# A change to a kernel

A Trainium2 kernel in Tile. Each change is traced through the code before it is run; then its result is given, and at the end why.

## The inputs

From the reference program:

~~~python
D_MODEL = 1024
BATCH = 1
SEQ = 512
DEPTH = 2
GRID_W = 64
CTX_LEN = 256
MLA_HEADS = 4
MLA_Q_RANK = 256
MLA_KV_RANK = 128
MLA_NOPE = 128
MLA_ROPE = 64
MLA_V = 128
MLA_SCALE = (MLA_NOPE + MLA_ROPE) ** -0.5
Q_BLOCK = 128
ROPE_BASE = 10000.0
ML_HEADS = 4
ML_DH = 64
ML_W = ML_HEADS * ML_DH
ML_CHUNK = 128
LRU_W = 256
LRU_BLOCKS = 4
LRU_BD = LRU_W // LRU_BLOCKS
CONV_W = 4
CONV_LEFT = 2
LRU_C = 8.0
D_FF = 4 * D_MODEL
EPS = 1e-6
MLA_IN = MLA_Q_RANK + MLA_KV_RANK + MLA_ROPE
ML_IN = 4 * ML_W + 4 * ML_HEADS
LRU_IN = 2 * LRU_W
D_IN = MLA_IN + ML_IN + LRU_IN
MIX_W = MLA_HEADS * MLA_V + ML_W + LRU_W
kernel_name = "hymba_style_mla_mlstm_rglru_diffusion_trunk"
_drawn_inputs = setup_inputs
def setup_inputs(seed: int = 0) -> dict:
    key = jax.random.key(seed)
    ks = jax.random.split(key, 24)
    L = DEPTH
    nrm = lambda k, shape, s: jax.random.normal(k, shape, jnp.float32) * s
    gk = jax.random.split(ks[11], 4)
    f_bias = jnp.linspace(3.0, 6.0, ML_HEADS, dtype=jnp.float32)
    ml_gate_bias = jnp.concatenate([
        nrm(gk[0], (L, ML_HEADS), 0.1),
        f_bias + nrm(gk[1], (L, ML_HEADS), 0.1),
        nrm(gk[2], (L, ML_HEADS), 0.1),
        f_bias + nrm(gk[3], (L, ML_HEADS), 0.1)], axis=-1)
    a0 = jax.random.uniform(ks[18], (L, 2, LRU_W), jnp.float32, minval=0.9, maxval=0.999)
    return {
        "x": nrm(ks[0], (BATCH, SEQ, D_MODEL), 1.0),
        "c": nrm(ks[1], (BATCH, D_MODEL), 1.0),
        "ctx": nrm(ks[2], (BATCH, CTX_LEN, D_MODEL), 1.0),
        "c_ctx": nrm(ks[3], (D_MODEL,), 1.0),
        "w_mod": nrm(ks[4], (L, D_MODEL, 6 * D_MODEL), 0.5 * D_MODEL ** -0.5),
        "b_mod": nrm(ks[5], (L, 6 * D_MODEL), 0.02),
        "w_in": nrm(ks[6], (L, D_MODEL, D_IN), D_MODEL ** -0.5),
        "mla_g_q": 1.0 + nrm(ks[7], (L, MLA_Q_RANK), 0.1),
        "mla_w_uq": nrm(ks[8], (L, MLA_Q_RANK, MLA_HEADS * (MLA_NOPE + MLA_ROPE)), MLA_Q_RANK ** -0.5),
        "mla_g_kv": 1.0 + nrm(ks[9], (L, MLA_KV_RANK), 0.1),
        "mla_w_ukv": nrm(ks[10], (L, MLA_KV_RANK, MLA_HEADS * (MLA_NOPE + MLA_V)), MLA_KV_RANK ** -0.5),
        "ml_gate_bias": ml_gate_bias,
        "lru_conv_w": nrm(ks[12], (L, CONV_W, LRU_W), CONV_W ** -0.5),
        "lru_conv_b": nrm(ks[13], (L, LRU_W), 0.02),
        "lru_w_a": nrm(ks[14], (L, 2, LRU_BLOCKS, LRU_BD, LRU_BD), LRU_BD ** -0.5),
        "lru_b_a": nrm(ks[15], (L, 2, LRU_W), 0.02),
        "lru_w_x": nrm(ks[16], (L, 2, LRU_BLOCKS, LRU_BD, LRU_BD), LRU_BD ** -0.5),
        "lru_b_x": nrm(ks[17], (L, 2, LRU_W), 0.02),
        "lru_lam": jnp.log(a0) - jnp.log1p(-a0),
        "w_out": nrm(ks[19], (L, MIX_W, D_MODEL), MIX_W ** -0.5),
        "w_ff1": nrm(ks[20], (L, D_MODEL, D_FF), D_MODEL ** -0.5),
        "w_ff2": nrm(ks[21], (L, D_FF, D_MODEL), D_FF ** -0.5),
        "final_g": 1.0 + nrm(ks[22], (D_MODEL,), 0.1),
    }
def setup_inputs(seed=0):
    import zlib
    import numpy as np
    out = dict(_drawn_inputs(seed))
    spreads = {}
    factors = {'mla_g_q': 8.0, 'mla_g_kv': 6.301, 'lru_conv_b': 4.437, 'lru_b_a': 31.519, 'lru_b_x': 8.0}
    for name, (base, spread) in spreads.items():
        noise = np.random.default_rng([zlib.crc32(name.encode()), seed]).standard_normal(out[name].shape)
        drawn = base * np.exp(spread * noise) if base else spread * noise
        out[name] = __import__('jax').numpy.asarray(drawn.astype(out[name].dtype))
    for name, factor in factors.items():
        out[name] = (out[name] * factor).astype(out[name].dtype)
    return out
~~~

## The kernel

This version passes the check below. Parts that the changes do not touch are left out, as marked.

~~~python
from contextlib import ExitStack
import numpy as np
import concourse.bass as bass
import concourse.tile as tile
from concourse import mybir
from concourse._compat import with_exitstack
F32 = mybir.dt.float32
F32R = mybir.dt.float32r
I32 = mybir.dt.int32
AF = mybir.ActivationFunctionType
OP = mybir.AluOpType
AX = mybir.AxisListType
PSUM = bass.MemoryType.PSUM
L = 2
D = 1024
NK = 8
SEQ = 512
CTX = 256
T = CTX + SEQ
NB = T // 128
NF = 32
FB = 4
NMR = 5
PACE = {"gates": (1.0, 0.79), "lru": (0.93, 0.86), "mod": (1.89, 0.0), "ml": (0.93, 1.21), "tail": (1.5, 1.5),
        "ybc": (3.0, 1.94), "att": (1.0, 0.85), "dot5": (6.0, 0.0), "dot": (7.44, 0.0), "steps": (1.2, 1.2), "pairs": (1.0, 1.0)}
MB = 1
EPS = 1e-6
H = 4
NOPE = 128
ROPE = 64
VD = 128
QR = 256
KVR = 128
SCALE = (NOPE + ROPE) ** -0.5
DH = 64
GRID_W = 64
NEG = -1e30
COL_CONVW, COL_CONVB, COL_BA, COL_BX = 0, 8, 10, 14
COL_GQ, COL_GKV, COL_GB, COL_BMOD = 18, 20, 21, 22
NCOL_L = 70
COL_FG = L * NCOL_L
COL_C = COL_FG + 8
NCOLS = COL_C + 16
CST_ID, CST_COS, CST_SIN, CST_MASK = 0, 128, 128 + SEQ, 128 + 2 * SEQ
NCST = 1408
BOTH = [(0, CTX), (CTX, T)]
LAT = [(CTX, T)]
HALVES = [(CTX, CTX + SEQ // 2), (CTX + SEQ // 2, T)]
PO = 1024 - T
@with_exitstack
def trunk_kernel(ctx, tc, ins, out, dbg=None):
    nc = tc.nc
    dma = nc.sync.dma_start
    act = nc.scalar.activation
    V = nc.vector
    mm = nc.tensor.matmul
    const = ctx.enter_context(tc.tile_pool(name="const", bufs=1))
    wp = ctx.enter_context(tc.tile_pool(name="wp", bufs=3))
    sl = ctx.enter_context(tc.tile_pool(name="sl", bufs=1))
    sp = ctx.enter_context(tc.tile_pool(name="sp", bufs=2))
    pp = ctx.enter_context(tc.tile_pool(name="pp", bufs=1, space=PSUM))
    dp = ctx.enter_context(tc.tile_pool(name="dp", bufs=1, space=bass.MemoryType.DRAM))
    gdma = nc.gpsimd.dma_start
    SLOTS = {"u": 16, "z": 16, "lx": 4, "ls": 4, "aw": 3}
    SB = 3120
    def slot(tag, name, dt=F32, shape=None):
        return view(sl.tile([128, SB // 4], dt, tag=tag, bufs=SLOTS[tag], name=name), shape)
    def view(t, shape):
        if shape is None:
            return t[:, :T]
        n = int(np.prod(shape))
        names = "abcd"[:len(shape)]
        return t[:, :n].rearrange(f"p ({' '.join(names)}) -> p {' '.join(names)}",
                                  **{c: v for c, v in zip(names[1:], shape[1:])})
    def ps2(name="p2"):
        return pp.tile([128, 1024], F32, tag="p2", bufs=3, name=name)
    def ps1(name="p1"):
        return pp.tile([128, 512], F32, tag="p1", bufs=2, name=name)
    def dump(key, ap):
        if dbg is not None and key in dbg:
            dma(dbg[key], ap)
    ident = const.tile([128, 128], F32, name="ident")
    dma(ident, ins["cst"][:, CST_ID:CST_ID + 128])
    cols = const.tile([128, NCOLS], F32, name="cols")
    dma(cols, ins["cols"])
    x = [const.tile([128, T], F32, name=f"x{k}") for k in range(NK)]
    cst = const.tile([128, NCST - 128], F32, name="cst")
    cosT, sinT = cst[:, 0:SEQ], cst[:, SEQ:2 * SEQ]
    mask = cst[:, 2 * SEQ:2 * SEQ + 256].rearrange("p (d t) -> p d t", d=2)
    lams = const.tile([128, L, 4], F32, name="lams")
    ones = const.tile([128, 1], F32, name="ones")
    nc.any.memset(ones, 1.0)
    nhalf = const.tile([128, 24], F32, name="nhalf")
    nc.any.memset(nhalf, -0.5)
    fold = const.tile([128, 2], F32, name="fold")
    V.reduce_sum(fold, ident.rearrange("p (j r) -> p r j", j=4)[:, 0:2], axis=AX.X)
    def col(l, c):
        return cols[:, l * NCOL_L + c:l * NCOL_L + c + 1]
    def run(g):
        for _ in g:
            pass
    def chain(*gens):
        for g in gens:
            yield from g
    def until(cond):
        while not cond():
            yield 0.3
    def slow(g, f):
        for c in g:
            yield f * c
    def weave(*gens):
        at = [[0.0, i, g] for i, g in enumerate(gens)]
        while any(e[2] is not filler for e in at):
            e = min(at)
            c = next(e[2], None)
            if c is None:
                at.remove(e)
            else:
                e[0] += c
                yield c
    def split_raw(src, shape, eng=None):
        raw = wp.tile(shape, F32, tag="raw", bufs=3, name="raw")
        dma(raw, src)
        hi = wp.tile(shape, F32R, tag="whi", name="whi")
        lo = wp.tile(shape, F32R, tag="wlo", name="wlo")
        nc.scalar.copy(hi, raw)
        (eng or V).tensor_tensor(lo, raw, hi.bitcast(F32), op=OP.subtract)
        return hi, lo
    def split_act(src, a, b, tag, name, shape=None, tag2=None):
        hi = slot(tag, name + "h", F32R, shape)
        lo = slot(tag2 or tag, name + "l", F32R, shape)
        h, w = (hi[:, a:b], lo[:, a:b]) if shape is None else (hi, lo)
        nc.scalar.copy(h, src)
        V.tensor_tensor(w, src, h.bitcast(F32), op=OP.subtract)
        return hi, lo
    PASSES = ((0, 0), (0, 1), (1, 0))
    def mm3(dst, w, r, first, last):
        for i, (a, b) in enumerate(PASSES):
            mm(dst, w[a], r[b], start=first and i == 0, stop=last and i == 2)
    def dense(ps, wk, rk, segs, M=128, po=PO):
        n = len(wk)
        for k in range(n):
            for i, (a, b) in enumerate(PASSES):
                for t0, t1 in segs:
                    mm(ps[:M, po + t0:po + t1], wk[k][a], rk[k][b][:, t0:t1],
                       start=(k == 0 and i == 0), stop=(k == n - 1 and i == 2))
            yield 1e-3 * (segs[-1][1] - segs[0][0]) * 1.3
    def rsqrt(v, n):
        y = sp.tile([128, 24], F32, tag="rsq", bufs=2, name="rsq")[:, :n]
        nc.gpsimd.tensor_tensor(y, v, nhalf[:, :n], op=OP.pow)
        return y
    class Norm:
        def __init__(self, segs, n, name):
            self.segs, self.n, self.name = segs, n, name
            self.acc = None
        def add(self, c, segs=None):
            a, e = (segs or self.segs)[0][0], (segs or self.segs)[-1][1]
            if self.acc is None:
                self.acc, self.has = slot("z", self.name + "acc"), set()
            if a not in self.has:
                self.has.add(a)
                act(self.acc[:, a:e], c[:, a:e], AF.Square)
            else:
                sq = slot("aw", self.name + "sq")
                act(sq[:, a:e], c[:, a:e], AF.Square)
                V.tensor_tensor(self.acc[:, a:e], self.acc[:, a:e], sq[:, a:e], op=OP.add)
        def columns(self, seg, out=None):
            a, e = seg
            nb = (e - a) // 128
            ps = ps1("nps")
            for i in range(nb):
                mm(ps[:, i:i + 1], self.acc[:, a + 128 * i:a + 128 * i + 128], ones, start=True, stop=True)
            v = sp.tile([128, 24], F32, tag="rsv", bufs=2, name="rsv")
            V.tensor_scalar(v[:, :nb], ps[:, :nb], 1.0 / self.n, EPS, op0=OP.mult, op1=OP.add)
            return ps, rsqrt(v[:, :nb], nb)
        def spread(self, seg, ps, y):
            for i in range((seg[1] - seg[0]) // 128):
                mm(ps[:, 128 * i:128 * i + 128], y[:, i:i + 1].to_broadcast([128, 128]), ident, start=True, stop=True)
            return ps[:, :seg[1] - seg[0]]
        def rinv(self, seg):
            return self.spread(seg, *self.columns(seg))
    cs = const.tile([128, NK, 32], F32, name="cs")
    nc.gpsimd.memset(cs, 0.0)
    act(cs[:, :, 0:2], cols[:, COL_C:COL_C + 16].rearrange("p (k r) -> p k r", r=2), AF.Silu)
    modv = [const.tile([128, 6, NK, 2], F32, name=f"mod{l}") for l in range(L)]
    def mod_vec(l, v, pace):
        ps = ps1("modp")
        for k in range(NK):
            w = wp.tile([128, D], F32, tag="raw", bufs=3, name="modw")
            dma(w, ins["w_mod"][k * 128:(k + 1) * 128, v * D:(v + 1) * D])
            for j in range(4):
                mm(ps[32 * j:32 * j + 32, :256], cs[:, k, :], w[:, 256 * j:256 * j + 256],
                   start=(k == 0), stop=(k == NK - 1))
            if k < NK - 1:
                yield pace
        st = sp.tile([128, 256], F32, tag="vw", bufs=2, name="modst")
        V.tensor_copy(st, ps[:, :256])
        pt = ps1("modt")
        for hh in range(2):
            nc.tensor.transpose(pt[:, 128 * hh:128 * hh + 128], st[:, 128 * hh:128 * hh + 128], ident)
        b0 = l * NCOL_L + COL_BMOD + v * NK
        for hh in range(2):
            o = modv[l][:, v].rearrange("p (j e) r -> p e j r", e=2)[:, hh]
            i0 = pt[:, 128 * hh:128 * hh + 128].rearrange("p (j r) -> p j r", j=4)[:, :, 0:2]
            i1 = cols[:, b0:b0 + NK].rearrange("p (j e) -> p e j", e=2)[:, hh].unsqueeze(2).to_broadcast([128, 4, 2])
            V.tensor_tensor(o, i0, i1, op=OP.add)
        if v in (1, 4):
            V.tensor_scalar(modv[l][:, v], modv[l][:, v], 1.0, None, op0=OP.add)
        yield pace
    def mod_rows(rows):
        for r in range(2):
            for i in range(2):
                rows.append(slot("z", "cb", shape=[512]))
        rows.append(slot("z", "modjunk", shape=[512]))
        for r in range(2):
            for i in range(2):
                dma(rows[4], ins["crow"][r:r + 1, 512 * i:512 * i + 512].to_broadcast([128, 512]))
                act(rows[2 * r + i], rows[4], AF.Silu)
                yield 1.0
    def mod_dot(l, v, pace, rows):
        junk = rows[4]
        acc = sp.tile([128, NK, 2, 2], F32, tag="modacc", bufs=1, name="modacc")
        for m in range(NK):
            w = wp.tile([128, D], F32, tag="raw", bufs=3, name="modw")
            dma(w, ins["w_modT"][6 * l + v - NMR, m])
            for r in range(2):
                for i in range(2):
                    V.scalar_tensor_tensor(junk, w[:, 512 * i:512 * i + 512], 1.0, rows[2 * r + i], op0=OP.mult, op1=OP.mult,
                                           accum_out=acc[:, m, i, r:r + 1])
            yield pace
        o = modv[l][:, v]
        V.tensor_tensor(o, acc[:, :, 0], acc[:, :, 1], op=OP.add)
        b0 = l * NCOL_L + COL_BMOD + v * NK
        V.tensor_tensor(o, o, cols[:, b0:b0 + NK].unsqueeze(2).to_broadcast([128, NK, 2]), op=OP.add)
        if v in (1, 4):
            V.tensor_scalar(o, o, 1.0, None, op0=OP.add)
        yield pace
    def mod_load(j, tags):
        ws = []
        for k in range(NK):
            ws.append(slot(next(tags), "modw", shape=[2, 256]))
            dma(ws[k], ins["w_mod"][128 * k:128 * k + 128].rearrange("p (v c) -> p v c", c=D)[:, 0:2, 256 * j:256 * j + 256])
        return ws
    def mod_block(j, ws):
        ps = ps1("modp")
        for k in range(NK):
            mm(ps[32 * (k % 4):32 * (k % 4) + 32], cs[:, k, :], ws[k], start=(k < 4), stop=(k >= 4))
        st = sp.tile([128, 2, 2, 128], F32, tag="nd", bufs=2, name="modst")
        V.tensor_copy(st, ps.rearrange("p (v h c) -> p v h c", v=2, h=2))
        pt = ps1("modt")
        for v in range(2):
            for h in range(2):
                o = 4 * v + 2 * h
                mm(pt[:, o:o + 2], st[:, v, h], fold, start=True, stop=True)
        b = cols[:, COL_BMOD:COL_BMOD + 2 * NK].rearrange("p (v m) -> p v m", v=2)[:, :, 2 * j:2 * j + 2]
        o = modv[0][:, 0:2, 2 * j:2 * j + 2]
        V.tensor_tensor(o, pt[:, 0:8].rearrange("p (v h r) -> p v h r", v=2, r=2),
                        b.unsqueeze(3).to_broadcast([128, 2, 2, 2]), op=OP.add)
        V.tensor_scalar(o[:, 1], o[:, 1], 1.0, None, op0=OP.add)
    def cond(seg):
        return 1 if seg[0] == 0 else 0
    def new_u():
        return [(slot("u", "uh", F32R), slot("u", "ul", F32R)) for _ in range(NK)]
    def modulate(l, v, s, rinv, chunks, u):
        r, Q = cond(s), slice(*s)
        for k in chunks:
            xn = slot("aw", "xn")
            scale, shift = [modv[l][:, v + i, k, r:r + 1] for i in (1, 0)]
            V.scalar_tensor_tensor(xn[:, Q], x[k][:, Q], scale, rinv, op0=OP.mult, op1=OP.mult)
            hi, lo = u[k]
            act(hi[:, Q], xn[:, Q], AF.Identity, bias=shift)
            V.scalar_tensor_tensor(lo[:, Q], xn[:, Q], shift, hi[:, Q].bitcast(F32), op0=OP.add, op1=OP.subtract)
    class Modulated:
        EARLY = 6
        def __init__(self, l, v, segs, norm):
            self.l, self.v, self.segs, self.norm = l, v, segs, norm
        def early(self):
            s = self.segs[0]
            self.u, self.rinv = new_u(), self.norm.rinv(s)
            yield
            for k in range(0, self.EARLY, 2):
                modulate(self.l, self.v, s, self.rinv, (k, k + 1), self.u)
                yield
        def finish(self, first):
            s, e = self.segs
            modulate(self.l, self.v, s, self.rinv, range(self.EARLY, NK), self.u)
            for k in range(NK // 2):
                first.step(s, k)
            y = self.norm.columns(e)
            for k in range(NK // 2, NK):
                first.step(s, k)
            rinv = self.norm.spread(e, *y)
            for k in range(NK):
                modulate(self.l, self.v, e, rinv, (k,), self.u)
                first.step(e, k)
                yield 2e-3 * (e[1] - e[0])
    class Output:
        def __init__(self, segs, norm):
            self.segs, self.norm = segs, norm
        def span(self, s):
            rinv = self.norm.rinv(s)
            for k in range(NK):
                if k % 2 == 0:
                    yield
                o = slot("u", "o")
                V.scalar_tensor_tensor(o[:, s[0]:s[1]], x[k][:, s[0]:s[1]], cols[:, COL_FG + k:COL_FG + k + 1],
                                       rinv, op0=OP.mult, op1=OP.mult)
                (dma, nc.scalar.dma_start)[k % 2](out[:, k, s[0] - CTX:s[1] - CTX], o[:, s[0]:s[1]])
        def early(self):
            yield from self.span(self.segs[0])
        def finish(self):
            run(self.span(self.segs[1]))
    def gated_add(l, v, m, ps, segs, po=PO):
        for s in segs:
            r = cond(s)
            V.scalar_tensor_tensor(x[m][:, s[0]:s[1]], ps[:, po + s[0]:po + s[1]],
                                   modv[l][:, v, m, r:r + 1], x[m][:, s[0]:s[1]],
                                   op0=OP.mult, op1=OP.add)
    def wchunks(hl):
        return [(hl[0][:, k], hl[1][:, k]) for k in range(NK)]
    def out_proj(l, y, sweeps, norm, after):
        early = after.early()
        for i, segs in enumerate(sweeps):
            for mp in range(NK // 2):
                w = split_raw(ins["w_outc"][l, 0, mp], [128, 2, 4, 128])
                for mi in range(2):
                    m = 2 * mp + mi
                    ps = ps2("outp")
                    yield from dense(ps, [(w[0][:, mi, j], w[1][:, mi, j]) for j in range(4)], y, segs)
                    gated_add(l, 2, m, ps, segs)
                    if i and mp:
                        next(early, None)
                    norm.add(x[m], segs)
    class First:
        def __init__(self, wks, rk, Ms):
            self.wks, self.rk, self.Ms = wks, rk, Ms
            self.ps = [ps2("first") for _ in wks]
        def step(self, s, k):
            for ps, wk, M in zip(self.ps, self.wks, self.Ms):
                for i, (a, b) in enumerate(PASSES):
                    mm(ps[:M, PO + s[0]:PO + s[1]], wk[k][a][:, :M], self.rk[k][b][:, s[0]:s[1]],
                       start=(k == 0 and i == 0), stop=(k == NK - 1 and i == 2))
    def in_chunk(l, u, c, segs, got, M=128):
        w = wchunks(split_raw(ins["w_inc"][l, c], [128, NK, 128]))
        ps = ps2("inp")
        yield from dense(ps, [(a[:, :M], b[:, :M]) for a, b in w], u, segs, M)
        got(ps)
    def in_gates(l, u, z):
        z["kg"] = slot("z", "kg")
        z["spare"] = [slot("lx", "xp", shape=[SB // 4]) for _ in range(2)]
        z["xb"] = [t[:, :T + 6] for t in z["spare"]]
        for xp in z["xb"]:
            nc.any.memset(xp[:, 0:2], 0.0)
            nc.any.memset(xp[:, CTX + 2:CTX + 5], 0.0)
            nc.any.memset(xp[:, T + 5:T + 6], 0.0)
        if l:
            w = [wchunks(split_raw(ins["w_inc"][l, c], [128, NK, 128])) for c in range(3)]
        else:
            raw, hi, lo = [[wp.tile([128, NK, 128], dt, tag=t, bufs=3, name=t) for _ in range(3)]
                           for t, dt in (("raw", F32), ("whi", F32R), ("wlo", F32R))]
            def load(j):
                for c in range(3):
                    dma(raw[c][:, 2 * j:2 * j + 2], ins["w_inc"][l, c, :, 2 * j:2 * j + 2])
            def split(j):
                for c in range(3):
                    r, h, o = [t[c][:, 2 * j:2 * j + 2] for t in (raw, hi, lo)]
                    nc.scalar.copy(h, r)
                    nc.gpsimd.tensor_tensor(o, r, h.bitcast(F32), op=OP.subtract)
            z["load"], z["split"] = load, split
            w = [wchunks(t) for t in zip(hi, lo)]
        first = First(w, u, [80, 128, 128])
        yield first
        act(z["kg"][:80], first.ps[0][:80, PO:], AF.Identity, bias=col(l, COL_GB)[:80])
        for xp, ps in zip(z["xb"], first.ps[1:]):
            nc.scalar.copy(xp[:, 2:2 + CTX], ps[:, PO:PO + CTX])
            nc.scalar.copy(xp[:, CTX + 5:T + 5], ps[:, PO + CTX:])
    def in_kvq(l, u, z, t0):
        z["kt"] = [slot("z", "kt", shape=[NB, 128]) for _ in range(2)]
        z["vt"] = [slot("z", "vt", shape=[NB, 2, DH + 1]) for _ in range(2)]
        for t in z["vt"]:
            nc.any.memset(t[:, :, :, DH:DH + 1], 1.0)
        for half in range(2):
            ws = [split_raw(ins["w_inkv"][l, half, i], [128, 4, 256]) for i in range(2)]
            for b in range(NB):
                ps = ps2("kvp")
                for k in range(NK):
                    w = ws[k // 4]
                    bs = slice(128 * b, 128 * b + 128)
                    mm3(ps[:, :256], (u[k][0][:, bs], u[k][1][:, bs]),
                        (w[0][:, k % 4], w[1][:, k % 4]), k == 0, k == NK - 1)
                    if k % 2:
                        yield 0.66
                for p in range(2):
                    pv = ps[:, 128 * p:128 * p + 128]
                    if half == 0:
                        nc.scalar.copy(z["kt"][p][:, b], pv)
                    else:
                        nc.scalar.copy(z["vt"][p][:, b, :, 0:DH], pv.rearrange("p (h d) -> p h d", h=2))
        z["q"] = [slot("z", "mlq") for _ in range(2)]
        for c in range(2):
            yield from in_chunk(l, u, 3 + c, BOTH if t0 == 0 else LAT,
                                lambda ps: act(z["q"][c][:, t0:], ps[:, PO + t0:], AF.Copy, scale=DH ** -0.5))
    def in_mla(l, u, z, t0):
        lat = BOTH if t0 == 0 else LAT
        z["ckv"] = slot("z", "ckv")
        def got_kv(ps):
            nc.scalar.copy(z["ckv"], ps[:, PO:])
            norm = Norm(BOTH, KVR, "ckvn")
            norm.add(z["ckv"])
            for s in BOTH:
                V.scalar_tensor_tensor(z["ckv"][:, s[0]:s[1]], z["ckv"][:, s[0]:s[1]], col(l, COL_GKV), norm.rinv(s),
                                       op0=OP.mult, op1=OP.mult)
        yield from in_chunk(l, u, 9, BOTH, got_kv)
        norm = Norm(lat, QR, "cqn")
        z["cq"] = []
        for c in range(2):
            def got(ps):
                norm.add(ps[:, PO:])
                g = col(l, COL_GQ + c)
                hi, lo = slot("z", "cqh", F32R), slot("z", "cql", F32R)
                act(hi[:, t0:], ps[:, PO + t0:], AF.Copy, scale=g)
                V.scalar_tensor_tensor(lo[:, t0:], ps[:, PO + t0:], g, hi[:, t0:].bitcast(F32),
                                       op0=OP.mult, op1=OP.subtract)
                z["cq"].append((hi, lo))
            yield from in_chunk(l, u, 10 + c, lat, got)
        qs = sp.tile([128, 2, NB], F32, tag="qsc", bufs=1, name="qsc")
        for s in lat:
            b = slice(s[0] // 128, s[1] // 128)
            _, y = norm.columns(s)
            V.tensor_scalar(qs[:, 0, b], y, SCALE, None, op0=OP.mult)
            V.tensor_scalar(qs[:, 1, b], y, -SCALE, None, op0=OP.mult)
        z["qsc"] = qs
        yield 0.5
    def in_outgates(l, u, z, t0):
        mla_keys(l, z)
        z["o"], z["gates"] = [slot("z", "o") for _ in range(2)], 0
        lat = BOTH if t0 == 0 else LAT
        for c in range(2):
            yield from in_chunk(l, u, 7 + c, lat,
                                lambda ps: act(z["o"][c][:, t0:], ps[:, PO + t0:], AF.Tanh, scale=0.5))
            z["gates"] += 1
        for c in range(2):
            def got(ps):
                g = slot("aw", "gelu")
                act(g[:, t0:], ps[:, PO + t0:], AF.Gelu_apprx_tanh)
                V.tensor_tensor(z["gb"][c][:, t0:], z["gb"][c][:, t0:], g[:, t0:], op=OP.mult)
                dump(f"yC{c}.{l}", z["gb"][c])
            yield from in_chunk(l, u, 5 + c, lat, got)
    def lru(l, z, t0):
        wl = wp.tile([128, 2, 2, 2, 128], F32, tag="raw", bufs=3, name="lruw")
        dma(wl, ins["w_lru"][l])
        lam = lams[:, l]
        t = sp.tile([128, 6, 4], F32, tag="lrus", bufs=1, name="lrus")
        V.tensor_scalar(t[:, 0], lam, -1.0, None, op0=OP.mult)
        V.tensor_tensor(t[:, 1], t[:, 0], lam, op=OP.max)
        act(t[:, 1], t[:, 1], AF.Exp, scale=-1.0)
        V.tensor_scalar(t[:, 2], t[:, 1], 2.0, None, op0=OP.add)
        V.reciprocal(t[:, 2], t[:, 2])
        V.tensor_tensor(t[:, 2], t[:, 1], t[:, 2], op=OP.mult)
        V.tensor_tensor(t[:, 3], t[:, 2], t[:, 2], op=OP.mult)
        V.memset(t[:, 4], 1.0 / 17.0)
        for n in (15, 13, 11, 9, 7, 5, 3, 1):
            V.tensor_tensor(t[:, 4], t[:, 4], t[:, 3], op=OP.mult)
            V.tensor_scalar(t[:, 4], t[:, 4], 1.0 / n, None, op0=OP.add)
        V.tensor_tensor(t[:, 4], t[:, 4], t[:, 2], op=OP.mult)
        V.tensor_scalar(t[:, 4], t[:, 4], 2.0, None, op0=OP.mult)
        V.scalar_tensor_tensor(t[:, 4], t[:, 0], 0.0, t[:, 4], op0=OP.max, op1=OP.add)
        V.tensor_scalar(t[:, 5], t[:, 4], -4.0, None, op0=OP.mult)
        hb = sp.tile([128, 8], F32, tag="lrub", bufs=1, name="lrub")
        V.tensor_scalar(hb, cols[:, l * NCOL_L + COL_BA:l * NCOL_L + COL_BA + 8], 0.5, None, op0=OP.mult)
        yield 1.0
        z["gb"] = [slot("z", "gb") for _ in range(2)]
        for c in range(2):
            xp = z["xb"][c]
            xst = slot("lx", "xs", shape=[SB // 4])
            z["spare"].append(xst)
            xs = xst[:, :T]
            w = [col(l, COL_CONVW + 4 * c + j) for j in range(4)]
            for a, b, off in ((0, CTX, 0), (CTX, T, 3)):
                V.tensor_scalar(xs[:, a:b], xp[:, a + off:b + off], w[0], col(l, COL_CONVB + c),
                                op0=OP.mult, op1=OP.add)
                for j in range(1, 4):
                    V.scalar_tensor_tensor(xs[:, a:b], xp[:, a + off + j:b + off + j], w[j], xs[:, a:b],
                                           op0=OP.mult, op1=OP.add)
                    yield 0.4
            sg, sp_ = {}, {}
            for d in range(2):
                for g in range(2):
                    ps = ps2("lrup")
                    for a, b in BOTH:
                        mm(ps[:, PO + a:PO + b], wl[:, g, d, c], xs[:, a:b], start=True, stop=True)
                    st = slot("ls", "sig", shape=[SB // 4])
                    if c == 1:
                        sp_[d, g] = st
                    s = st[:, :T]
                    act(s, ps[:, PO:], AF.Tanh, scale=0.5, bias=hb[:, 4 * g + 2 * d + c:4 * g + 2 * d + c + 1])
                    sg[d, g] = s
                    yield 1.3
            z["spare"] += [sp_[k] for k in ((0, 1), (1, 1), (0, 0), (1, 0)) if k in sp_]
            av, wv = [], []
            for d in range(2):
                cz = t[:, 5, 2 * d + c:2 * d + c + 1]
                r, i = sg[d, 0], sg[d, 1]
                a = slot("aw", "lru_a")
                act(a, r, AF.Exp, scale=cz, bias=cz)
                act(r, r, AF.Tanh, scale=cz, bias=cz)
                V.scalar_tensor_tensor(i, i, 1.0, xs, op0=OP.add, op1=OP.mult)
# ... lines 508 to 518 left out
            for d in range(2):
# ... lines 520 to 523 left out
                else:
                    for s0, s1, ini in ((0, CTX, 0.0), (CTX, T, h[:, 0:1])):
                        V.tensor_tensor_scan(h[:, s0:s1][:, ::-1], a[:, s0:s1][:, ::-1], i[:, s0:s1][:, ::-1],
                                             initial=ini, op0=OP.mult, op1=OP.add)
# ... lines 528 to 531 left out
    R = 36
    def ml_gates(l, z):
        kg = z["kg"]
        def row(tag, name, init=False):
            t = slot(tag, name)[:R]
            if init:
                nc.any.memset(t, 0.0)
            return t
# ... lines 540 to 548 left out
        V.scalar_tensor_tensor(lf, fg, 0.0, lf, op0=OP.min, op1=OP.subtract)
# ... lines 550 to 556 left out
        V.tensor_tensor_scan(m[0:4], lf[0:4], ig[0:4], initial=0.0, op0=OP.add, op1=OP.max)
        for s0, s1, ini in ((0, CTX, 0.0), (CTX, T, m[32:36, 0:1])):
            V.tensor_tensor_scan(m[32:36, s0:s1][:, ::-1], lf[32:36, s0:s1][:, ::-1], ig[32:36, s0:s1][:, ::-1],
                                 initial=ini, op0=OP.add, op1=OP.max)
# ... lines 561 to 571 left out
        V.tensor_tensor(r, bb, m, op=OP.subtract)
# ... lines 573 to 583 left out
        P = slice(0, 4)
        V.tensor_copy(w2[P, 0:128], r[P, 0:128])
        V.tensor_tensor(c3(w2[P, 128:]), c3(r[P, 128:]), bc(m[P, 127:T - 1:128], NB - 1), op=OP.add)
        P = slice(32, 36)
# ... lines 588 to 603 left out
        wold = sp.tile([128, 2, 2, NB], F32, tag="wold", bufs=1, name="wold")
# ... lines 605 to 614 left out
        rd = dp.tile([2, 4, T], F32, name=f"r{l}")
# ... lines 616 to 619 left out
    def mlstm(l, z, t0):
        b0 = t0 // 128
        r, colt, wold = z["r"], z["colt"], z["wold"]
        def ccol(i, off, d, h, b):
            c = off + 32 * d + h
            return colt[i][:, b, c:c + 1]
# ... lines 626 to 635 left out
        C = [view(t, [NB, 2, DH + 1]) for t in z["spare"][4:6]]
# ... lines 637 to 639 left out
        for i in range(NB - 1):
            for d in range(2):
                b, nb = order[d][i], order[d][i + 1]
                vw = sp.tile([128, H, DH + 1], F32, tag="vw", bufs=2, name="vw")
# ... lines 644 to 664 left out
        B = slice(b0, NB)
        sT, nd = {}, {}
        def weights(h, d, w):
            w["w"] = wT = slot("aw", "wT")
            gdma(wT[:, t0:], r[d, h:h + 1, t0:].to_broadcast([128, T - t0]))
            for b in range(b0, NB):
                V.scalar_tensor_tensor(wT[:, 128 * b:128 * b + 128], wT[:, 128 * b:128 * b + 128], ccol(0, 0, d, h, b),
                                       mask[:, d], op0=OP.add, op1=OP.add)
            act(wT[:, t0:], wT[:, t0:], AF.Exp)
        def scores(h):
            p, hp = h // 2, slice(64 * (h % 2), 64 * (h % 2) + 64)
            sT[h] = ps2("sT")
            for b in range(b0, NB):
                bs = slice(128 * b, 128 * b + 128)
                mm(sT[h][:, PO + 128 * b:PO + 128 * b + 128], kT[p][hp, bs], z["q"][p][hp, bs], start=True, stop=True)
        def inter(h):
            p, hp = h // 2, slice(64 * (h % 2), 64 * (h % 2) + 64)
            for d in range(2):
                nd[h, d] = sp.tile([128, NB, DH + 1], F32, tag="nd", bufs=2, name="nd")
# ... lines 684 to 694 left out
        def products(h, d, w):
            p, j, wT = h // 2, h % 2, w["w"]
            w["pn"] = ps1("pn")
            for b in range(b0, NB):
                mm(w["pn"][:, 65 * b:65 * b + 65], wT[:, 128 * b:128 * b + 128], z["vt"][p][:, b, j], start=True, stop=True)
        def output(h, d, w):
            p, j = h // 2, h % 2
            nd_ = nd.pop((h, d))
            V.tensor_tensor(nd_[:, B], nd_[:, B], w["pn"][:, 65 * b0:65 * NB].rearrange("p (b c) -> p b c", c=65), op=OP.add)
            den = sp.tile([128, NB, 1], F32, tag="den", bufs=2, name="den")
# ... lines 705 to 714 left out
        def finish(p):
            ms = sp.tile([128, NB, 2], F32, tag="hms", bufs=2, name="hms")
            sq = slot("aw", "hsq", shape=[NB, 2, DH])
            act(sq[:, B], hsum[p][:, B], AF.Square)
            V.reduce_sum(ms[:, B], sq[:, B], axis=AX.X)
            V.tensor_scalar(ms[:, B], ms[:, B], 4.0 / DH, 4.0 * EPS, op0=OP.mult, op1=OP.add)
            ri = rsqrt(ms[:, B].rearrange("p b h -> p (b h)"), nbl * 2).rearrange("p (b h) -> p b h", h=2)
            yield PACE["tail"][l]
            for j in range(2):
                V.tensor_tensor(hsum[p][:, B, j], hsum[p][:, B, j], ri[:, :, j:j + 1].to_broadcast([128, nbl, DH]),
                                op=OP.mult)
                yield 0.4
            yield from until(lambda: z["gates"] > p)
            pt = ps2("hT")
            for b in range(b0, NB):
                nc.tensor.transpose(pt[:, PO + 128 * b:PO + 128 * b + 128],
                                    hsum[p][:, b].rearrange("p h d -> p (h d)"), ident)
            V.scalar_tensor_tensor(z["o"][p][:, t0:], z["o"][p][:, t0:], 1.0, pt[:, PO + t0:], op0=OP.add, op1=OP.mult)
            dump(f"yB{p}.{l}", z["o"][p])
            yield 1.3
        steps = [(h, d, {}) for h in range(H) for d in range(2)]
        f = nbl / NB
        for i in range(len(steps) + 1):
# ... lines 738 to 740 left out
            if i:
# ... lines 742 to 751 left out
                if i == 4:
                    side = finish(0)
                elif i > 4:
                    for _ in range(2):
                        yield next(side, 0.0)
        yield from side
        yield from finish(1)
        z["spare"].clear()
    def wsl(w, a):
        return w[0][:, a:a + 128], w[1][:, a:a + 128]
    def mla_keys(l, z):
        kr, sw = [view(t, None) for t in z["spare"][6:8]]
        kg = z["kg"]
        for g in range(2):
            gdma(kr[64 * g:64 * g + 64], kg[0:64])
        for g in range(4):
            gdma(sw[32 * g:32 * g + 32, CTX:], kg[32 * (1 - g % 2):32 * (1 - g % 2) + 32, CTX:])
        z["krsw"] = kr, sw
    def mla_queries(l, z, t0):
# ... lines 771 to 775 left out
        def rotary(p):
            x0, x1 = ps2("qrp"), ps2("qrp")
            yield from dense(x0, [wsl(wr, 256 * c + 128 * p) for c in range(2)], z["cq"], lat)
            yield from dense(x1, [wsl(wr, 512 + 256 * c + 128 * p) for c in range(2)], z["cq"], LAT)
            xr, sw = slot("aw", "xr"), slot("aw", "sw")
            if t0 == 0:
                nc.scalar.copy(xr[:, :CTX], x0[:, PO:PO + CTX])
            V.tensor_tensor(sw[:, CTX:], x1[:, PO + CTX:], sinT, op=OP.mult)
            V.tensor_tensor(xr[:, CTX:], x0[:, PO + CTX:], cosT, op=OP.mult)
            V.tensor_tensor(xr[:, CTX:], xr[:, CTX:], sw[:, CTX:], op=OP.add)
            for j in range(2):
                a, b = slice(64 * j, 64 * j + 64), slice(64 - 64 * j, 128 - 64 * j)
# ... lines 788 to 791 left out
        def nope(h):
            ps = ps2("qnp")
            yield from dense(ps, [wsl(wn, 512 * c + 128 * h) for c in range(2)], z["cq"], lat)
            qn[h] = split_act(ps[:, PO + t0:], t0, T, "u", "qn")
        def latent(h):
            ps = ps2("qkp")
            yield from dense(ps, [wsl(wuk, 128 * h)], [qn.pop(h)], lat)
            z["qk"].append(split_act(ps[:, PO + t0:], t0, T, "uuzz"[h], "qk"))
        def tokens():
            pt = ps2("ckvT")
            for b in range(NB):
                nc.tensor.transpose(pt[:, PO + 128 * b:PO + 128 * b + 128], z["ckv"][:, 128 * b:128 * b + 128], ident)
            z["ckvT"] = split_act(pt[:, PO:], 0, T, "u", "ckvT")
            z["ckvn"] = split_act(z["ckv"], 0, T, "u", "ckv")
            yield 1.0
        def keys():
            kr, sw = z["krsw"]
            V.tensor_tensor(sw[:, CTX:], sw[:, CTX:], sinT, op=OP.mult)
            V.tensor_tensor(kr[:, CTX:], kr[:, CTX:], cosT, op=OP.mult)
            V.tensor_tensor(kr[:, CTX:], kr[:, CTX:], sw[:, CTX:], op=OP.add)
            z["kr"] = split_act(kr, 0, T, "z", "krhl")
            dump(f"kr.{l}", kr)
            yield 1.0
        yield from chain(nope(0), rotary(0), latent(0), nope(1), tokens(), rotary(1), latent(1), nope(2), keys(),
                         nope(3), latent(2), latent(3))
    def attention(l, z, t0):
        lat = BOTH if t0 == 0 else LAT
        ckv, ckvT, kr = z["ckvn"], z["ckvT"], z["kr"]
        raw = wp.tile([128, 512], F32, tag="raw", bufs=3, name="raw")
        dma(raw, ins["w_uv"][l])
        wuv = split_act(raw, 0, 512, "u", "wuv")
        z["yA"] = []
        def scores(b):
# ... lines 825 to 827 left out
            S = ps2("S")
# ... lines 829 to 836 left out
            mx = sp.tile([128, 4], F32, tag="mx", bufs=4, name="mx")
# ... lines 838 to 859 left out
        def values(b):
# ... lines 861 to 870 left out
            if b["last"]:
                ps = ps2("yA")
                run(dense(ps, [wsl(wuv, VD * b["h"])], [ol], lat))
                z["yA"].append(split_act(ps[:, PO + t0:], t0, T, "zuuz"[b["h"]], "yA"))
        blocks = []
        for h in range(H):
            head = {}
            for s0, s1 in lat:
                for g0 in range(s0, s1, 256):
                    g = {"g0": g0}
                    for qi in range(2):
                        q0 = g0 + 128 * qi
                        blocks.append({"h": h, "hp": slice(64 * (h % 2), 64 * (h % 2) + 64), "qs": slice(q0, q0 + 128),
                                       "nkey": CTX if s0 == 0 else T, "g": g, "qi": qi, "head": head,
                                       "last": q0 + 128 == T})
        n = len(blocks)
        for i in range(n + 2):
            if i < n:
                scores(blocks[i])
                yield 2.0 * blocks[i]["nkey"] / T
            yield from until(lambda: not z["spare"])
            if 0 <= i - 1 < n:
                transpose(blocks[i - 1])
                yield 1.2 * blocks[i - 1]["nkey"] / T
            if 0 <= i - 2 < n and blocks[i - 2]["qi"] == 1:
                values(blocks[i - 2])
                yield 1.9 * blocks[i - 2]["nkey"] / T + blocks[i - 2]["last"]
    def mlp(l, segs, sweeps, mod, norm, after):
        t0 = segs[0][0]
        u = mod.u
        def act2(f, ps):
            t = slot("aw", "hrelu")
            act(t[:, t0:], ps[:, PO + t0:], AF.Relu)
            act(t[:, t0:], t[:, t0:], AF.Square)
            hi = slot("z", "hh", F32R)
            lo = slot("lx" if f % 2 else "ls", "hl", F32R)
            V.tensor_copy(hi[:, t0:], t[:, t0:])
            V.tensor_tensor(lo[:, t0:], t[:, t0:], hi[:, t0:].bitcast(F32), op=OP.subtract)
            return hi, lo
        def ff1(f):
            hs = []
            if f == 0:
                first = First([wchunks(split_raw(ins["w_ff1c"][l, i], [128, NK, 128])) for i in range(3)], u, [128] * 3)
                yield from mod.finish(first)
                hs = [act2(f, ps) for ps in first.ps]
            for i in range(len(hs), FB):
                w = wchunks(split_raw(ins["w_ff1c"][l, f * FB + i], [128, NK, 128]))
                ps = ps2("ff1")
                yield from dense(ps, w, u, segs)
                hs.append(act2(f, ps))
            h[f] = hs
        def ff2(f):
            early = after.early()
            for n, sg in enumerate(sweeps if f == NF // FB - 1 else [segs]):
                for mp in range(NK // 2):
                    w = split_raw(ins["w_ff2c"][l, f, mp], [128, 2, FB, 128])
                    for mi in range(2):
                        m = 2 * mp + mi
                        ps = ps2("ff2")
                        yield from dense(ps, [(w[0][:, mi, i], w[1][:, mi, i]) for i in range(FB)], h[f], sg)
                        gated_add(l, 5, m, ps, sg)
                        if n and mp:
                            next(early, None)
                        if f == NF // FB - 1:
                            norm.add(x[m], sg)
        h = {}
        yield from ff1(0)
        for f in range(1, NF // FB):
            yield from ff1(f)
            yield from ff2(f - 1)
            del h[f - 1]
        yield from ff2(NF // FB - 1)
    tags = iter(["z"] * 13 + ["ls"] * 4 + ["lx"] * 2 + ["z"] * 13)
    norm = Norm([(0, T)], D, "n1")
    for k in range(NK):
        dma(x[k][:, :CTX], ins["ctxT"][:, k])
        dma(x[k][:, CTX:], ins["xT"][:, k])
        norm.add(x[k])
        mm(ps1("warm"), ident, x[k][:, :512], start=True, stop=True)
    filler = None
    for l in range(L):
        last = l == L - 1
        segs = LAT if last else BOTH
# ... lines 954 to 956 left out
        if l == 0:
# ... lines 958 to 963 left out
            z["load"](1)
            rinv, ps = slot("z", "rinv"), ps2("nsp")
            norm.spread((0, T), ps[:, PO:], norm.columns((0, T))[1])
            nc.scalar.copy(rinv, ps[:, PO:])
            z["split"](0)
            mod_block(0, modw[0])
            for j in range(4):
                for s in BOTH:
                    modulate(l, 0, s, rinv[:, s[0]:s[1]], (2 * j, 2 * j + 1), u)
                if j < 2:
                    modw[j + 2] = mod_load(j + 2, tags)
                    z["load"](j + 2)
                steps = [(s, k) for k in (2 * j, 2 * j + 1) for s in BOTH]
                for i, (s, k) in enumerate(steps + [(0, 0)]):
# ... lines 978 to 980 left out
                    if i < 4:
                        first.step(s, k)
            dma(lams, ins["lams"])
            dma(cst, ins["cst"][:, 128:])
        else:
            u = after.u
            g = in_gates(l, u, z)
            run(after.finish(next(g)))
        run(g)
        filler = chain(*[mod_vec(0, v, PACE["mod"][0]) for v in range(2, 5)]) if l == 0 else None
        side = [filler] if filler else []
        run(weave(in_kvq(l, u, z, t0), slow(ml_gates(l, z), PACE["gates"][l]), slow(lru(l, z, t0), PACE["lru"][l]), *side))
        run(chain(*side))
        def ybc():
            y = [split_act(t[:, t0:], t0, T, tg, "yBC") for t, tg in zip(z["o"] + z["gb"], "zzzz")]
            for mp in range(NK // 2):
                w = split_raw(ins["w_outc"][l, 1, mp], [128, 2, 4, 128])
                for mi in range(2):
                    for s in segs:
                        ps = ps1("outp")
                        yield from dense(ps, [(w[0][:, mi, j], w[1][:, mi, j]) for j in range(4)], y, [s], po=-s[0])
                        gated_add(l, 2, 2 * mp + mi, ps, [s], po=-s[0])
        run(weave(chain(in_mla(l, u, z, t0), in_outgates(l, u, z, t0), mla_queries(l, z, t0),
                        slow(attention(l, z, t0), PACE["att"][l])),
                  chain(slow(mlstm(l, z, t0), PACE["ml"][l]), until(lambda: "yA" in z), slow(ybc(), PACE["ybc"][l]))))
        spans = [s for sw in sweeps for s in sw]
        norm = Norm(segs, D, "n2")
        mod = Modulated(l, 3, spans, norm)
        run(out_proj(l, z["yA"], sweeps, norm, mod))
        dump(f"xmid{l}", x[0])
        norm = Norm(segs, D, "n1")
        after = Output(spans, norm) if last else Modulated(l + 1, 0, spans, norm)
        if l == 0:
            rows = []
# ... lines 1015 to 1017 left out
        side = [filler] if filler else []
        run(weave(mlp(l, segs, sweeps, mod, norm, after), *([filler] if filler else [])))
        run(filler or ())
        dump(f"xend{l}", x[0])
    after.finish()
def _layout(i):
    f = np.float32
    A = np.ascontiguousarray
    a = {}
    a["xT"] = A(i["x"][0].T.reshape(NK, 128, SEQ).transpose(1, 0, 2))
    a["ctxT"] = A(i["ctx"][0].T.reshape(NK, 128, CTX).transpose(1, 0, 2))
    wm = i["w_mod"].reshape(L, D, 6, D)
    a["w_mod"] = A(wm[0, :, :NMR].reshape(D, NMR * D))
# ... lines 1031 to 1062 left out
    for l in range(L):
# ... lines 1064 to 1071 left out
        c[:, o + COL_BMOD:o + COL_BMOD + 48] = i["b_mod"][l].reshape(48, 128).T
    c[:, COL_FG:COL_FG + 8] = i["final_g"].reshape(8, 128).T
    cc = np.stack([i["c"][0].reshape(8, 128).T, i["c_ctx"].reshape(8, 128).T], axis=-1)
    c[:, COL_C:COL_C + 16] = cc.reshape(128, 16)
    a["cols"] = c
    a["lams"] = A(i["lru_lam"].reshape(L, 4, 128).transpose(2, 0, 1))
    a["crow"] = np.stack([i["c"][0], i["c_ctx"]])
# ... lines 1079 to 1085 left out
    k[:, CST_COS:CST_COS + SEQ] = np.tile(co, (4, 1))
# ... lines 1087 to 1092 left out
def kernel(**inputs):
    import concourse.bacc as bacc
    from concourse.bass_utils import run_bass_kernel_spmd
    arrays = _layout({k: np.asarray(v) for k, v in inputs.items()})
    nc = bacc.Bacc("TRN2", target_bir_lowering=False, num_devices=1)
    aps = {k: nc.dram_tensor(f"in_{k}", v.shape, mybir.dt.from_np(v.dtype), kind="ExternalInput").ap()
           for k, v in arrays.items()}
    out = nc.dram_tensor("out_T", (128, NK, SEQ), F32, kind="ExternalOutput").ap()
# ... lines 1101 to 1106 left out
~~~

## The check

Each version is built for the chip and then run in the instruction-level simulator with its race detector on. The run must end, and the outputs must be finite and agree with the reference within bounds. A version can fail by a data race, a semaphore race, a deadlock, NaN or inf, wrong values, a read of memory that it has not written, or a refusal by the build. The simulator fills memory that was never written with NaN and refuses most reads of bytes that still belong to an earlier tile. Tile gives a tile its slot at its first write; tiles of one tag take their slots in the order in which the code first writes them, while other ready work may be reordered; a deadlock over slots is found when the kernel is built. The race detector takes semaphore waits and drains, with what follows from them, as order. Queue order serves between TensorE's matmuls and transposes, except in the row-tile case below; on another engine it does not order a compute instruction's write after an earlier compute instruction's read, whatever the distance. It also counts as data races, when nothing orders them, two engines on one PSUM bank and 32-partition quadrant, reads included; two matmuls from different row tiles of one tiling mode into one bank and quadrant; and two Pool instructions in which different Q7 cores both read or both write the same 16 partitions, the cores being counted from each operand's start partition. A wait on an engine's compute instruction covers its earlier compute instructions. Most reads of SBUF or PSUM bytes last written under another tensor's name are refused, padding included.

## Change 1, to the kernel above

~~~diff
--- before.py
+++ after.py
@@ -297,19 +297,22 @@
     class Output:
         def __init__(self, segs, norm):
             self.segs, self.norm = segs, norm
-        def span(self, s):
-            rinv = self.norm.rinv(s)
+        def chunks(self, s, rinv):
             for k in range(NK):
-                if k % 2 == 0:
-                    yield
                 o = slot("u", "o")
                 V.scalar_tensor_tensor(o[:, s[0]:s[1]], x[k][:, s[0]:s[1]], cols[:, COL_FG + k:COL_FG + k + 1],
                                        rinv, op0=OP.mult, op1=OP.mult)
                 (dma, nc.scalar.dma_start)[k % 2](out[:, k, s[0] - CTX:s[1] - CTX], o[:, s[0]:s[1]])
+                yield
         def early(self):
-            yield from self.span(self.segs[0])
+            self.rest = self.chunks(self.segs[0], self.norm.rinv(self.segs[0]))
+            yield
+            yield from self.rest
         def finish(self):
-            run(self.span(self.segs[1]))
+            s = self.segs[1]
+            y = self.norm.columns(s)
+            run(self.rest)
+            run(self.chunks(s, self.norm.spread(s, *y)))
     def gated_add(l, v, m, ps, segs, po=PO):
         for s in segs:
             r = cond(s)
~~~

### Trace

1. The diff has one class, `Output`, in three hunks.
 - `span` becomes `chunks(s, rinv)`. The reciprocal norm comes in as an argument, and the `yield` moves from before each even `k` to after every `k`. Tags and buffers touched: `o` (tag "u", 16 slots), `x[k]`, `cols`, the `rinv` PSUM view (tag "p1", 2 slots) and `out`.
 - `early` builds `self.rest`, yields once, then delegates with `yield from self.rest`.
 - `finish` calls `norm.columns(segs[1])`, runs `self.rest`, then spreads and runs the chunks of the second span.
 No shape, dtype, index or explicit semaphore changes.

2. Who drives `early`? `Output` is built only for `last`, as `after = Output(spans, norm)`, and goes to `mlp`. Inside, `ff2(f)` starts with `early = after.early()` and calls `next(early, None)` under `if n and mp:`. For f = 0..6 the sweeps are `[segs]`, so n is only 0 and the generator is never started. For f = 7, `sweeps` is enumerated. The line that sets `sweeps` is left out. However, `Output` uses `segs[0]` and `segs[1]`, with `segs[0]` reached only through `next(early, None)` at n ≥ 1. The passing version wrote all of `out`, so there are two sweeps of one span each, which fits `HALVES`: (256, 512) and (512, 768).

3. Number of calls: n = 1, mp = 1, 2, 3, mi = 0, 1, which makes six calls of `next`.

4. The old code by hand:
 - Call 1 makes `rinv` and stops before k = 0.
 - Call 2 issues chunks 0 and 1.
 - Call 3 issues 2 and 3.
 - Call 4 issues 4 and 5.
 - Call 5 issues 6 and 7 and ends.
 - Call 6 gets the default None.
 All eight chunks of the first half were issued inside `ff2`.

5. The new code by hand:
 - Call 1 evaluates `self.norm.rinv(self.segs[0])` at once, because it is an argument, creates the `chunks` generator without running its body, and stops at the bare `yield`.
 - Call 2 enters `yield from self.rest` and issues chunk 0.
 - Call 3 issues chunk 1.
 - Call 4 issues chunk 2.
 - Call 5 issues chunk 3.
 - Call 6 issues chunk 4 and suspends after it.
 Chunks 5, 6 and 7 of columns 256 to 511 remain. The intent is that `run(self.rest)` in `finish` issues them, between the columns and the spread of the second half.

6. Is `self.rest` still alive when `finish` runs? At the end of call 6, `early` is suspended inside `yield from self.rest`. The only reference to that outer generator is the local `early` of `ff2(7)`. After `norm.add(x[m], sg)` for the last m, `ff2(7)` returns, its frame is cleared, and the suspended generator loses its last reference.
 Python finalizes a suspended generator by calling `close()`. A close on a generator that waits in `yield from` is passed on to the inner iterator: `self.rest.close()` is called first. That the `Output` object holds another reference to `self.rest` does not prevent this, since close acts on the generator itself and not on a reference count. `chunks` has no `try`, so GeneratorExit ends it at its `yield` after k = 4.

7. Could the closing come later than `finish`? `mlp` ends with `yield from ff2(NF // FB - 1)`. For l = 1 `filler` is None, so `run(weave(mlp(...)))` drives `mlp` alone until `next(e[2], None)` gives None and the entry is removed. That requires `ff2(7)` to have returned. `after.finish()` comes after the loop over l. The close therefore precedes `run(self.rest)` on every build, independent of any device schedule.

8. What `finish` then does: `y = self.norm.columns(s)` issues the two column matmuls and the power step for the second half. `run(self.rest)` iterates over a closed generator, which raises StopIteration at once, so no instruction is issued and no Python error appears. `run(self.chunks(s, ...))` is a fresh generator that runs to its end and writes all eight chunks of `out[:, k, 256:512]`.

9. Coverage of `out_T`, shape (128, 8, 512): the first half `0:256` is written for k = 0..4, the second `256:512` for k = 0..7. The elements `out[:, 5:8, 0:256]` have no other writer; the only store to `out` printed is the one in `chunks`. That is 128 × 3 × 256 = 98304 fp32 values never written.

10. Does anything fail before the output is examined?
 - PSUM tag "p1": the first-half norm tile's last reader is now chunk 4, written in the code before the second half's `columns` takes the next of two slots. No slot cycle arises.
 - Tag "u": five plus eight tiles `o`, fewer than the former sixteen. Reuse is in first-write order and each store's read ends its tile's life.
 - `norm.columns(s)` reads `acc` for (512, 768), whose `add` calls for all eight m were issued in the second sweep. Nothing is read unwritten.
 - `y` holds an SBUF tile with tag "rsq" and two slots; the first span's copy is read by its spread before that. This closes.
 - Operands of `scalar_tensor_tensor` are as before: one PSUM input `rinv`, and SBUF `x[k]`, which keeps to the Trainium skill's PSUM page limit of one PSUM tensor input on VectorE.

11. How the gap shows: no instruction in the kernel reads `out`, so no in-kernel read is refused. The build has no printed check that an external output is fully covered. The simulator fills memory that was never written with NaN, so the returned array holds NaN in chunks 5 to 7 of the first 256 latent tokens. If the output buffer were instead handed in with zeros, the same gap would be finite wrong values, which is a less likely reading.

12. Weighing: the tiling, slots and order of the new code hold. The certain fault is on the Python side: dropping the outer generator closes `self.rest` through `yield from`, and three of eight chunks are never stored. The forecast is that the run ends and the output is not finite.

Verdict before the run: it produces NaN or inf (chance of passing: 4 in 100).

### Result

The version produced NaN or inf.

~~~text
output 0 (1, 512, 1024): relative error nan (under 2e-2 is asked for); farthest at (0, 0, 640): nan for -1.5227597951889038; 98304 of 524288 elements are not finite
~~~

## Trying a fix

Step 6 found it: closing `early` closes `self.rest` through `yield from`. The message's 98304 non-finite elements are 128 × 3 × 256, and feature 640 at token 0 begins chunk 5. `self.rest` must outlive `early`; `Modulated.early` delegates to no shared generator.

~~~diff
--- before.py
+++ after.py
@@ -308,5 +308,6 @@
             self.rest = self.chunks(self.segs[0], self.norm.rinv(self.segs[0]))
             yield
-            yield from self.rest
+            for _ in self.rest:
+                yield
         def finish(self):
             s = self.segs[1]
~~~

A close of `early` now ends only its own loop; `self` still holds the suspended `chunks`, so `run(self.rest)` stores chunks 5 to 7. The first `rinv` stays live while `columns` takes the second of two "p1" slots; the remaining chunks need no further one. Tag "u" serves eight plus eight tiles in 16 slots, as before. A hidden slot or order fault seems unlikely, so a pass is expected. Chance of passing: 95 in 100.

The patched version passed the check.

The run confirms that the patched version keeps the last three chunks of the first span and meets no slot or order fault; it was not run on a chip. The patch cures the fault, adds no ordering and gives up no part of the change: leftover chunks still come between `columns` and `spread` in `finish`.

## Why change 1 failed

The deciding rule is Python's: closing a generator that waits in `yield from` also closes the inner one, whoever else holds it. A plain `for` over an iterator that `self` still holds passes no close on.

Before the change, `early` delegated to a `span` that the fifth of the six calls ran to its end, so nothing was left to lose when `ff2` returned. `finish` made a fresh one for the second span.

A chip would be harmed too: the failing program holds no instruction that stores those outputs, so they would keep whatever the buffer held (not run).

The trace in hindsight. Step 6 decided it, with step 3's count of six calls, step 5's walk through them and step 7's proof that the close precedes `finish`. Step 9's total agrees with the message.

Step 1 is false in "in three hunks": the change was printed as one hunk.

Step 2 inferred the two sweeps from the passing behaviour, since the line that sets `sweeps` is left out. The result bears this out: NaN at token 0 and three missing chunks of 256 columns fit a first span of (256, 512). It also settles step 11's doubt between NaN and finite zeros.

To carry over. When a change stores an inner generator for later use and also delegates to it with `yield from`, check whether the outer generator can be dropped while suspended, because its close ends the inner one and whatever it had left to issue is silently lost.
